# A change to a kernel

A Trainium2 kernel in raw Bass. Each change is traced through the code before it is run; then its result is given, and at the end why.

## The inputs

From the reference program:

~~~python
D_MODEL = 1024
BATCH = 1
SEQ = 2048
DEPTH = 1
CHUNK = 64
N_META = 16
D_MIX = 2 * D_MODEL
SB_WIDTH = D_MIX // 2
SB_HEAD_DIM = 64
SB_HEADS = SB_WIDTH // SB_HEAD_DIM
SB_QBLOCK = 128
SSD_WIDTH = D_MIX - SB_WIDTH
SSD_HEAD_DIM = 64
SSD_HEADS = SSD_WIDTH // SSD_HEAD_DIM
SSD_GROUPS = 2
SSD_HEADS_PER_GROUP = SSD_HEADS // SSD_GROUPS
SSD_STATE = 128
SSD_CONV = 4
SSD_XBC = SSD_WIDTH + 2 * SSD_GROUPS * SSD_STATE
IN_WIDTHS = (SB_WIDTH, SB_WIDTH, SB_WIDTH, SB_WIDTH, SSD_WIDTH, SSD_XBC, SSD_HEADS)
D_IN = sum(IN_WIDTHS)
EPS = 1e-5
DT_MIN = 1e-3
DT_MAX = 1e-1
kernel_name = "hybrid_stickbreak_ssd_block"
_drawn_inputs = setup_inputs
def setup_inputs(seed: int = 0) -> dict:
    key = jax.random.key(seed)
    ks = jax.random.split(key, 13)
    nrm = jax.random.normal
    x = nrm(ks[0], (BATCH, SEQ, D_MODEL), jnp.float32)
    meta_tokens = nrm(ks[1], (N_META, D_MODEL), jnp.float32)
    norm_w = 1.0 + 0.02 * nrm(ks[2], (DEPTH, D_MODEL), jnp.float32)
    w_in = nrm(ks[3], (DEPTH, D_MODEL, D_IN), jnp.float32) * D_MODEL ** -0.5
    conv_w = nrm(ks[4], (DEPTH, SSD_CONV, SSD_XBC), jnp.float32) * SSD_CONV ** -0.5
    conv_b = 0.02 * nrm(ks[5], (DEPTH, SSD_XBC), jnp.float32)
    dt0 = jnp.exp(jax.random.uniform(ks[6], (DEPTH, SSD_HEADS), jnp.float32,
                                     minval=math.log(DT_MIN), maxval=math.log(DT_MAX)))
    dt_bias = dt0 + jnp.log(-jnp.expm1(-dt0))
    a_log = jnp.log(jax.random.uniform(ks[7], (DEPTH, SSD_HEADS), jnp.float32, minval=1.0, maxval=16.0))
    d_skip = 1.0 + 0.1 * nrm(ks[8], (DEPTH, SSD_HEADS), jnp.float32)
    sb_norm_w = 1.0 + 0.02 * nrm(ks[9], (DEPTH, SB_WIDTH), jnp.float32)
    ssd_norm_w = 1.0 + 0.02 * nrm(ks[10], (DEPTH, SSD_WIDTH), jnp.float32)
    w_out = nrm(ks[11], (DEPTH, D_MIX, D_MODEL), jnp.float32) * D_MIX ** -0.5
    final_norm_w = 1.0 + 0.02 * nrm(ks[12], (D_MODEL,), jnp.float32)
    return {"x": x, "meta_tokens": meta_tokens, "norm_w": norm_w, "w_in": w_in,
            "conv_w": conv_w, "conv_b": conv_b, "dt_bias": dt_bias, "a_log": a_log,
            "d_skip": d_skip, "sb_norm_w": sb_norm_w, "ssd_norm_w": ssd_norm_w,
            "w_out": w_out, "final_norm_w": final_norm_w}
def setup_inputs(seed=0):
    import zlib
    import numpy as np
    out = dict(_drawn_inputs(seed))
    spreads = {}
    factors = {'meta_tokens': 2.964,
     'conv_b': 3.799,
     'sb_norm_w': 5.717,
     'ssd_norm_w': 5.745,
     'final_norm_w': 2.892}
    for name, (base, spread) in spreads.items():
        noise = np.random.default_rng([zlib.crc32(name.encode()), seed]).standard_normal(out[name].shape)
        drawn = base * np.exp(spread * noise) if base else spread * noise
        out[name] = jnp.asarray(drawn.astype(out[name].dtype))
    for name, factor in factors.items():
        out[name] = (out[name] * factor).astype(out[name].dtype)
    return out
~~~

## The kernel

This version passes the check below. Parts that the changes do not touch are left out, as marked.

~~~python
from contextlib import ExitStack
import concourse.bass as bass
from concourse import mybir
ALU = mybir.AluOpType
ACT = mybir.ActivationFunctionType
F32 = mybir.dt.float32
F32R = mybir.dt.float32r
BF16 = mybir.dt.bfloat16
P = 128
D = 1024
KB = D // P
SEQ = 2048
META = 16
T = META + SEQ
NT = SEQ // P
W = 512
NW = SEQ // W
HEAD = 64
HEADS = 16
PAIRS = HEADS // 2
STATE = 128
GROUPS = 2
HPG = HEADS // GROUPS
SPANS = 2 * HPG + 2
CONV = 4
XBC = D + 2 * GROUPS * STATE
XB = XBC // P
EPS = 1e-5
START = 4
MB = 2 * KB
Q_SCALE = HEAD ** -0.5
NEVER = -(2.0 ** 100)
class Memory:
    past = []
# ... lines 35 to 45 stand in the diff
        if self.at_once:
            Memory.clear(self.nc)
# ... lines 48 to 53 left out
    def sbuf(self, name, shape, dt=F32):
        return self.ctx.enter_context(self.nc.sbuf_tensor(name, shape, dt))
    def psum(self, name, shape, dt=F32):
        return self.ctx.enter_context(self.nc.psum_tensor(name, shape, dt))
    def sem(self, name):
        self.semaphores.append(self.nc.alloc_semaphore(name))
        return self.semaphores[-1]
    def sems(self, name, n):
        return [self.sem(f"{name}_{i}") for i in range(n)]
    def adopt(self, early):
        self.semaphores.extend(early.semaphores)
class Early:
    def __init__(self, nc, ctx):
        self.nc, self.ctx, self.semaphores = nc, ctx, []
    def sbuf(self, name, shape, dt=F32):
        return self.ctx.enter_context(self.nc.sbuf_tensor(name, shape, dt))
    def sem(self, name):
        self.semaphores.append(self.nc.alloc_semaphore(name))
# ... lines 72 to 77 stand in the diff
    def __init__(self, nc, ctx, norm_w, w_dt, dt_rows):
        self.norm_w, self.w_dt, self.dt_rows = norm_w, w_dt, dt_rows
        def sbuf(name, shape, dt=F32):
            return ctx.enter_context(nc.sbuf_tensor(name, shape, dt))
        self.half = sbuf("f_half", [P, 2, KB, W])
        self.meta_u = sbuf("f_meta_u", [P, KB, 2 * META])
        self.ident = sbuf("f_ident", [P, P])
        self.fold = sbuf("f_fold", [P, META])
        self.nw = sbuf("f_nw", [P, KB])
        self.power = sbuf("f_power", [P, 1])
        self.wd = sbuf("f_wd", [P, KB, 2 * META])
        self.dt_bias = sbuf("f_dt_bias", [P, HEADS])
        self.rate = sbuf("f_rate", [P, HEADS])
def front_stage(nc, x, meta, w_pairs, conv_wb, front, dt_tok, scratch):
# ... lines 92 to 100 left out
    UNITS = len(KIND)
# ... lines 102 to 105 left out
    RING, OUTS = 4, 8
    HALF = W
    TILE = META + W
    LEAD = CONV
# ... lines 110 to 142 left out
    def place(n, c):
        return ORDER[kind(n)].index(c)
# ... lines 145 to 159 left out
    def conv_steps():
        done, count = {}, 0
# ... lines 162 to 170 left out
    with ExitStack() as ctx:
        m_ = Memory(nc, ctx, at_once=True)
        half, meta_u, ident, fold, nw, power, wd = (front.half, front.meta_u, front.ident, front.fold, front.nw,
# ... lines 174 to 184 left out
        ring = m_.sbuf("f_out", [P, OUTS * TILE])
# ... lines 186 to 201 left out
        w_loaded = m_.sems("f_w_loaded", 2)
# ... lines 203 to 213 left out
        stored = m_.sems("f_stored", OUTS)
        side_first, side_kept, side_second, side_out = (m_.sem(f"f_side_{n}") for n in ("first", "kept", "second", "out"))
# ... lines 216 to 226 left out
        FIRST_TILES = NT // 2 + 1
        LAST = FIRST_TILES - 1
# ... lines 229 to 298 left out
        def values(n):
# ... lines 300 to 303 left out
        def _(sp):
# ... lines 305 to 314 left out
            def store(n, c):
# ... lines 316 to 325 left out
                first = t0 + (META - lead if name in ("k", "conv") else 0)
# ... lines 327 to 367 left out
        def _(pe):
# ... lines 369 to 378 left out
            def multiply(m):
                n, i = divmod(m, PRODUCTS)
                p, first = n // UNITS, n % UNITS == 0
# ... lines 382 to 396 left out
                hi, lo = l_hi[m % RING], l_lo[m % RING]
# ... lines 398 to 465 left out
            def turn_values(n, c):
# ... lines 467 to 476 left out
                raw = out_tile(n, c, "raw")
# ... lines 478 to 579 left out
                nc.scalar.copy(out_tile(n, 0, "raw")[:, 0:W], bank_x[:, :]).then_inc(v_raw, 1)
# ... lines 581 to 749 left out
        def _(dve):
# ... lines 751 to 757 left out
            def spare_sums(p, i, ks=range(KH)):
                for k in ks:
# ... lines 760 to 762 left out
                    if i == 1:
                        dve.wait_ge(first_weighed, START + (FIRST_TILES if k >= 2 else 8))
                        first, second = b, a
                    elif i == 2 and p:
                        await_right_sum(dve, p, 1, k)
                        dve.wait_ge(act_out, finished(LAST_CONV, CONV_ORDER[-1]))
                        first, second = d, right_source(p, 1, k)
                    elif i == 2:
                        await_right_low(dve, p, 1, k)
                        first, second = d, to
                    elif i == 4:
                        await_right_sum(dve, p, 1, k)
                        dve.wait_ge(side_first, START + 2)
                        first, second = d, b
                    else:
                        await_right_low(dve, p, 2, k)
                        first, second = c, to
# ... lines 780 to 784 left out
                    return out_tile(n, c, "raw")[:, 0:W]
# ... lines 786 to 819 left out
            def tap_step(out, shifted, blk, tap):
# ... lines 821 to 823 left out
                else:
                    dve.wait_ge(conv_step, START + conv_count[0])
                    done = nc.vector.scalar_tensor_tensor(out=out, in0=shifted, scalar=taps[:, blk, tap:tap + 1],
# ... lines 827 to 829 left out
            def convolve(n, c, part):
# ... lines 831 to 834 left out
                if part == 0:
# ... lines 836 to 845 left out
                    if meta_here(n, c % 2):
                        for tap in range(CONV):
                            first = LEAD - CONV + 1 + tap
# ... lines 849 to 866 left out
            def finish_side(n):
                dve.wait_ge(side_second, START + SIDE_AT[n] + 1)
                if SIDE[n] == "dt":
                    done = nc.vector.tensor_tensor(dt_tok[:, DT_TILE[n]:DT_TILE[n] + 4, 0, :],
                                                   side[:, 0:4 * HEADS].rearrange("p (t h) -> p t h", h=HEADS),
                                                   front.dt_bias[:, :].unsqueeze(1).to_broadcast([P, 4, HEADS]), ALU.add)
                elif SIDE[n] == "dt meta":
                    done = nc.vector.tensor_tensor(dt_tok[0:META, 0, 0, :], side[0:META, 0:HEADS],
# ... lines 875 to 1054 left out
class ScanEarly(Early):
    def __init__(self, nc, ctx, scratch, d_cols):
        super().__init__(nc, ctx)
        self.scratch, self.d_cols = scratch, d_cols
        self.upper, self.later = self.sbuf("s_upper", [P, P]), self.sbuf("s_later", [P, P])
        self.ones, self.ident = self.sbuf("s_ones", [P, P]), self.sbuf("s_ident", [P, P])
        self.d_col = self.sbuf("s_d_col", [P, KB])
        self.xc = [self.sbuf(f"s_xc{s}", [P, XB, P]) for s in range(2)]
        self.zt = [self.sbuf(f"s_zt{s}", [P, KB, P]) for s in range(2)]
        self.sums = self.sbuf("s_sums", [P, 3, NT, HEADS])
        self.lag = [self.sbuf(f"s_lag{s}", [P, GROUPS, P], F32R) for s in range(2)]
        self.rise = [self.sbuf(f"s_rise{s}", [P, GROUPS, HPG, P], F32R) for s in range(2)]
        self.rise_loaded = self.sems("s_rise_loaded", 2)
        self.d_loaded, self.filled, self.made = self.sem("d_loaded"), self.sem("s_filled"), self.sem("s_made")
        self.x_loaded, self.bc_loaded, self.zt_loaded = (self.sems(f"{n}_loaded", 2) for n in ("x", "bc", "zt"))
# ... lines 1070 to 1086 left out
    def constants(self, pool):
        nc = self.nc
        for tile in (self.upper, self.later):
            nc.gpsimd.memset(tile[:, :], 1.0).then_inc(self.filled, 1)
        nc.gpsimd.memset(self.ident[:, :], 0.0).then_inc(self.filled, 1)
        nc.gpsimd.memset(self.ones[:, :], 1.0).then_inc(self.made, 1)
        pool.wait_ge(self.filled, START + 3)
        nc.gpsimd.affine_select(out=self.upper[:, :], in_=self.upper[:, :], compare_op=ALU.is_ge, fill=0.0, base=0,
                                pattern=[[1, P]], channel_multiplier=-1).then_inc(self.made, 1)
        nc.gpsimd.affine_select(out=self.later[:, :], in_=self.later[:, :], compare_op=ALU.is_gt, fill=0.0, base=0,
                                pattern=[[-1, P]], channel_multiplier=1).then_inc(self.made, 1)
        nc.gpsimd.affine_select(out=self.ident[:, :], in_=self.ident[:, :], compare_op=ALU.not_equal, fill=1.0,
                                base=0, pattern=[[-1, P]], channel_multiplier=1).then_inc(self.made, 1)
def scan_stage(nc, scratch, dt_tok, state, scan, attention):
    with ExitStack() as ctx:
# ... lines 1102 to 1104 left out
        upper, later, ones, ident, d_col, xc, zt = (scan.upper, scan.later, scan.ones, scan.ident, scan.d_col, scan.xc,
# ... lines 1106 to 1118 left out
        pseg = m.psum("s_pseg", [P, HPG, P])
        pyo, pyd, pst = m.psum("s_pyo", [P, W]), m.psum("s_pyd", [P, W]), m.psum("s_pst", [P, W])
        def per_unit(name):
            return [m.sems(f"{name}{s}", GROUPS) for s in range(2)]
        first_xc = m.sbuf("s0_xc", [P, KB + GROUPS, META])
        first_b = m.sbuf("s0_b", [META, GROUPS, STATE])
        first_decay = m.sbuf("s0_decay", [META, HEADS])
# ... lines 1126 to 1132 stand in the diff
        first_loaded, first_turned, first_decay_ready, first_b_ready = (m.sem(f"s0_{n}") for n in (
            "loaded", "turned", "decay_ready", "b_ready"))
        first_xdt_ready, first_xde_ready, first_summed, first_state = (m.sem(f"s0_{n}") for n in (
            "xdt_ready", "xde_ready", "summed", "state"))
        d_loaded, made, x_loaded, bc_loaded, zt_loaded = scan.d_loaded, scan.made, scan.x_loaded, scan.bc_loaded, scan.zt_loaded
        bc_ready, b_ready, cbm_ready = m.sems("bc_ready", 2), m.sems("b_ready", 2), m.sems("cbm_ready", 2)
# ... lines 1139 to 1144 left out
        stored = m.sems("s_stored", GROUPS)
        m.start()
        block = ctx.enter_context(nc.Block())
        PAIRS_OF_CHUNKS = NT // 2
# ... lines 1149 to 1162 left out
        def pipeline(eng, *stages):
            EACH = 2 * GROUPS
            LAST = PAIRS_OF_CHUNKS - 1
# ... lines 1166 to 1179 left out
        def _(sp):
            def store(s, g, i):
                sp.wait_ge(gated_ready[s][g], i + 1 + START)
                sp.dma_start(scratch["mixed"][KB + g * GB:KB + (g + 1) * GB, :, bass.ds(i * (2 * P) + s * P, P)]
                             .rearrange("b p t -> p b t"), gated[g][:, :, :]).then_inc(stored[g], 16)
# ... lines 1185 to 1227 left out
        def _(pool):
# ... lines 1229 to 1243 left out
            def fade(s, g, i):
                hs = slice(g * HPG, (g + 1) * HPG)
                pool.wait_ge(off_done[s][g], i + 1 + START)
                own = state[:, g, :].rearrange("p (h c) -> p h c", h=HPG)
# ... lines 1248 to 1261 left out
        def _(pe):
# ... lines 1263 to 1286 left out
            def front(s, g, i):
# ... lines 1288 to 1297 left out
                ps, pg, count = before(s, g, i)
# ... lines 1299 to 1318 left out
            def multiply(s, g, i):
                ps, pg, count = before(s, g, i)
# ... lines 1321 to 1368 left out
        def _(dve):
# ... lines 1370 to 1373 left out
            for b, of in enumerate((pyo[:, 0:P], px[:, 0, :])):
                dve.wait_ge(cum_high, START + b + 1)
                nc.vector.tensor_tensor(by_step[1][b][:, :], of, by_step[0][b][:, :].bitcast(F32),
                                        ALU.subtract).then_inc(cum_low, 1)
# ... lines 1378 to 1391 left out
            dve.wait_ge(made, START + 4)
# ... lines 1393 to 1426 left out
def attention_units():
    units = []
    for c in range(NW):
        units += [(c, c, qi) for qi in (0, 1, 2, None, 3)]
        for k in range(c - 1, -1, -1):
# ... lines 1432 to 1444 stand in the diff
        self.ident16 = self.sbuf("a_ident16", [P, P], BF16)
        self.since = [self.sbuf(f"a_since{one}", [P, P], BF16) for one in range(2)]
        self.zeroed, self.made = self.sem("a_zeroed"), self.sem("a_made")
        self.k_loaded = [self.sems(f"k_loaded{slot}", 2) for slot in range(2)]
        self.v_loaded = self.sems("v_loaded", 2)
        self.q_loaded, self.gate_loaded = self.sems("q_loaded", 2), self.sems("gate_loaded", 2)
    def load_keys(self, sp, pair, part):
        slot = pair % 2
        t0, t1 = ((0, W + META), (W + META, T))[part]
        for tile, name in ((self.k_high, "k_hi"), (self.k_low, "k_lo")):
            sp.dma_start(tile[slot][:, t0:t1].bitcast(F32),
                         self.scratch[name][pair, :, t0:t1]).then_inc(self.k_loaded[slot][part], 16)
    def load_values(self, sp, pair):
# ... lines 1458 to 1460 left out
        sp.dma_start(self.v[slot][0:META, NT, :],
                     self.scratch["v"][SEQ:T, pair * P:(pair + 1) * P]).then_inc(self.v_loaded[slot], 16)
    def load_queries(self, sp, ch):
        pair, c, r = ch // NW, ch % NW, ch % 2
        for tile, name in ((self.q_high, "q_hi"), (self.q_low, "q_lo")):
            sp.dma_start(tile[r][:, :].bitcast(F32),
                         self.scratch[name][pair, :, c * W:(c + 1) * W]).then_inc(self.q_loaded[r], 16)
    def load_gate(self, sp, ch):
        pair, c, r = ch // NW, ch % NW, ch % 2
        sp.dma_start(self.gate[r][:, :], self.scratch["gate"][pair, :, c * W:(c + 1) * W]).then_inc(self.gate_loaded[r], 16)
    def constants(self, pool):
        nc = self.nc
        for tile in (self.ident, self.ident16, *self.since):
            nc.gpsimd.memset(tile[:, :], 0.0).then_inc(self.zeroed, 1)
        pool.wait_ge(self.zeroed, 4)
        for tile in (self.ident, self.ident16):
            nc.gpsimd.affine_select(out=tile[:, :], in_=tile[:, :], compare_op=ALU.not_equal, fill=1.0, base=0,
                                    pattern=[[-1, P]], channel_multiplier=1).then_inc(self.made, 1)
        for one in range(2):
            nc.gpsimd.affine_select(out=self.since[one][:, :], in_=self.since[one][:, :], compare_op=ALU.is_gt, fill=1.0,
                                    base=-one, pattern=[[1, P]], channel_multiplier=-1).then_inc(self.made, 1)
def attention_stage(nc, scratch, early, late):
    UNITS = attention_units()
    U = len(UNITS)
    N = PAIRS * U
    CH = PAIRS * NW
    QB = W // P
    KEEPS, RS, AS, ATS = 3, 6, 10, 3
# ... lines 1489 to 1513 left out
    BY_REAL = [n for n in range(N) if not is_tail(n)]
    def side(n):
        return REAL[n]
    def group(n):
        c, k, _ = unit(n)
        first = next(x for x in range(n, -2, -1) if x < 0 or (chunk_of(x), unit(x)[1]) != (chunk_of(n), k)) + 1
        return first, QB + 1 if c == k else QB
    GROUP = [group(n) for n in range(N)]
    def member(n, qi):
        first, count = GROUP[n]
# ... lines 1524 to 1535 left out
    EVACS = {engine: [sum((on_act(x // 2, x % 2)) == (engine == "act") for x in range(y)) for y in range(2 * N + 1)]
             for engine in ("act", "dve")}
    def last_of_chunk(ch):
        return max(n for n in range(ch // NW * U, (ch // NW + 1) * U) if chunk_of(n) == ch)
    LAST = [last_of_chunk(ch) for ch in range(CH)]
    with ExitStack() as ctx:
        m_ = Memory(nc, ctx)
        def ring(name, n, shape, dt=F32):
            return [m_.sbuf(f"a_{name}{r}", list(shape), dt) for r in range(n)]
        m_.adopt(early)
        k_high, k_low, q_high, q_low, v, gate = early.k_high, early.k_low, early.q_high, early.q_low, early.v, early.gate
# ... lines 1547 to 1553 stand in the diff
        turn = [m_.psum(f"a_turn{h}", [P, W]) for h in range(2)]
        o = m_.psum("a_o", [P, W])
        floor_words = m_.psum("a_floor", [P, W])
        floor = floor_words[:, :].bitcast(BF16)
# ... lines 1558 to 1564 stand in the diff
        turned = m_.sems("a_turned", 2)
        wt_act, wt_dve = m_.sem("wt_act"), m_.sem("wt_dve")
        applied, out_ready = m_.sem("applied"), m_.sem("out_ready")
        m_.start()
        block = ctx.enter_context(nc.Block())
# ... lines 1570 to 1575 left out
        def _(sp):
# ... lines 1577 to 1582 left out
            for ch in range(CH):
                pair, c = ch // NW, ch % NW
                if ch + 2 < CH:
                    sp.wait_ge(z_ready, START + LAST[ch] + 1)
                    early.load_queries(sp, ch + 2)
                if c == NW - 1 and pair + 2 < PAIRS:
                    sp.wait_ge(z_ready, START + LAST[ch] + 1)
                    for part in range(2):
                        early.load_keys(sp, pair + 2, part)
                sp.wait_ge(out_ready, START + ch + 1)
                sp.dma_start(scratch["mixed"][pair, :, c * W:(c + 1) * W], out[ch % 2][:, :]).then_inc(stored[ch % 2], 16)
                if ch + 2 < CH:
                    early.load_gate(sp, ch + 2)
# ... lines 1596 to 1612 stand in the diff
                c, k, qi = unit(n)
                pair, ch = n // U, chunk_of(n)
                slot, qb = pair % 2, QB - 1 if qi is None else qi
                if n == 0 or chunk_of(n - 1) != ch:
                    pe.wait_ge(q_loaded[ch % 2], START + 32 * (ch // 2 + 1))
# ... lines 1618 to 1630 left out
                mm.then_inc(z_ready, 1)
            def turn_block(m):
                first, count = GROUP[m]
# ... lines 1634 to 1646 left out
            def apply(m):
                b, j, first_q, rows = block_of(m)
                pair, ch = m // U, chunk_of(m)
                first = m == 0 or chunk_of(m - 1) != ch
                if first:
                    if ch % NW == 0:
                        pe.wait_ge(v_loaded[pair % 2], START + 32 * (pair // 2 + 1))
                    if ch >= 1:
                        pe.wait_ge(out_ready, START + ch)
# ... lines 1656 to 1661 left out
                mm.then_inc(applied, 1)
            pe.wait_ge(made, START + 4)
# ... lines 1664 to 1680 left out
        def _(act):
            nc.scalar.preload_act_table_set("sigmoid_and_others")
            def sigmoids(n):
                tn = width(n)
                lo = W + 1 if is_tail(n) else 0
                act.wait_ge(z_ready, START + n + 1)
# ... lines 1687 to 1712 left out
        def _(dve):
# ... lines 1714 to 1737 left out
                        mm.then_inc(scanned, 1)
            def gated(ch):
# ... lines 1740 to 1746 stand in the diff
                    scan(n, 0)
                if 0 <= n - LAG < N:
# ... lines 1749 to 1753 left out
                if n - LAG - 1 in LAST:
                    gated(LAST.index(n - LAG - 1))
# ... lines 1756 to 1762 left out
        def _(pool):
# ... lines 1764 to 1768 left out
            def weigh(n):
                r = REAL[n]
                tn = mult_width(n)
                if r >= AS:
                    first, count = GROUP[BY_REAL[r - AS]]
                    for h in range(2):
                        pool.wait_ge(turned[h], START + first + count)
# ... lines 1776 to 1780 left out
                done = nc.gpsimd.tensor_tensor(tile[:, :, 0:tn], beta[r % KEEPS][:, :, 0:tn], rest[r % RS][:, :, 1:tn + 1],
# ... lines 1782 to 1791 left out
            def older(part, first):
                return nc.gpsimd.affine_select(out=part, in_=part, compare_op=ALU.is_gt, fill=0.0, base=-first,
                                               pattern=[[0, 2], [-1, part.shape[2]]], channel_multiplier=1)
            for n in range(N):
                if not is_tail(n):
                    weigh(n)
            late.weigh(pool, 1)
# ... lines 1799 to 1804 stand in the diff
        self.scratch, self.w_out, self.group_w = scratch, w_out, group_w
        self.h = [self.sbuf(f"o_h{s}", [P, D]) for s in range(2)]
        self.y = [self.sbuf(f"o_y{s}", [P, D]) for s in range(2)]
        self.g = [self.sbuf("o_g0", [P, MB, P])]
        self.g_hi, self.g_lo = [self.sbuf("o_g_hi0", [P, MB, P], F32R)], [self.sbuf("o_g_lo0", [P, MB, P], F32R)]
        self.first_hi, self.first_lo = self.sbuf("o_first_hi", [P, D], F32R), self.sbuf("o_first_lo", [P, D], F32R)
        self.sq_sum = [self.sbuf("o_sq_sum0", [P, 2, P])]
# ... lines 1812 to 1831 stand in the diff
                         self.scratch["mixed"][q * KB:(q + 1) * KB, :, bass.ds(i * (2 * P) + s * P, P)]
                         .rearrange("b p t -> p b t")).then_inc(self.g_loaded[s][q], 16)
    def load_first(self, sp):
        self.load_g(sp, 0, 0)
# ... lines 1836 to 1842 left out
    def weight_high(self, act):
        act.wait_ge(self.w_loaded[0], 16)
        self.nc.scalar.activation(self.first_hi[:, :], self.staging[0][:, :], ACT.Copy).then_inc(self.w_high, 1)
    def weight_low(self, dve):
        dve.wait_ge(self.w_high, 1)
        self.nc.vector.tensor_tensor(self.first_lo[:, :], self.staging[0][:, :], self.first_hi[:, :].bitcast(F32),
                                     ALU.subtract).then_inc(self.w_low, 1)
# ... lines 1850 to 1860 left out
    def high(self, act, q):
        act.wait_ge(self.ssd_weighed if q else self.weighed[0], 1)
        self.nc.scalar.activation(self.half_of(self.g_hi[0], q), self.half_of(self.g[0], q),
                                  ACT.Copy).then_inc(self.ssd_high if q else self.g_high[0], 1)
    def low(self, pool, q):
        pool.wait_ge(self.ssd_weighed if q else self.weighed[0], 1)
        pool.wait_ge(self.ssd_high if q else self.g_high[0], 1)
        self.nc.gpsimd.tensor_tensor(self.half_of(self.g_lo[0], q), self.half_of(self.g[0], q),
                                     self.half_of(self.g_hi[0], q).bitcast(F32), ALU.subtract).then_inc(self.ssd_low if q else self.g_low[0], 1)
def output_stage(nc, scratch, x, final_w, out, early):
# ... lines 1871 to 1878 stand in the diff
        early.g_hi.append(m.sbuf("o_g_hi1", [P, MB, P], F32R))
        early.g_lo.append(m.sbuf("o_g_lo1", [P, MB, P], F32R))
# ... lines 1881 to 1888 stand in the diff
        f_var = [m.sbuf(f"o_f_var{s}", [P, 1]) for s in range(2)]
        f_rstd = [m.sbuf(f"o_f_rstd{s}", [P, 1]) for s in range(2)]
        pss = m.psum("o_pss", [P, 2])
# ... lines 1892 to 1901 stand in the diff
            own.append(m.sem(name))
        g_loaded = early.g_loaded
        h_loaded = m.sems("h_loaded", 2)
        squared, reduced = early.squared, early.reduced
        weighed, g_high, g_low = early.weighed, early.g_high, early.g_low
        ssq_ready, var_ready, rstd_ready = m.sems("o_ssq_ready", 2), m.sems("o_var_ready", 2), m.sems("o_rstd_ready", 2)
        acc_ready = [[m.sems(f"o_acc_ready{s}{n}", 2) for n in range(NH)] for s in range(2)]
        half_added = [m.sems(f"half_added{s}", NH) for s in range(2)]
# ... lines 1910 to 1922 stand in the diff
                if not (isinstance(i, int) and i == 0):
                    front(1, i)
# ... lines 1925 to 1931 left out
            body(LOOPS - 1, False)
        @block.sync
# ... lines 1934 to 1948 stand in the diff
                sp.wait_ge(g_low[s], i + 1 + START)
                early.load_g(sp, s, i + 1)
            def step(i, more):
# ... lines 1952 to 1954 left out
                for s in range(2):
                    sp.wait_ge(y_ready[s], i + 1 + START)
                    sp.dma_start(out[0, bass.ds(i * (2 * P) + s * P, P), :], y[s][:, :]).then_inc(stored[s], 16)
                    if more:
                        load_h(s, i + 1)
            with sp.Fori(0, LOOPS - 1) as i:
                step(i, True)
            step(LOOPS - 1, False)
            for s in range(2):
# ... lines 1964 to 1971 stand in the diff
                nc.gpsimd.tensor_tensor(rstd[s][:, :], var[s][:, :], power[:, :], ALU.pow).then_inc(rstd_ready[s], 1)
                pool.wait_ge(f_var_ready[s], i + 1 + START)
                nc.gpsimd.tensor_tensor(f_rstd[s][:, :], f_var[s][:, :], power[:, 0:1], ALU.pow).then_inc(f_rstd_ready[s], 1)
            pipeline(pool, lambda s, i: None, back, lambda: back(0, 0))
        @block.tensor
        def _(pe):
            pe.wait_ge(made, START + 2)
            def sums_of_squares(s, i):
                pe.wait_ge(var_ready[1 - s], i + s + START)
                for q in range(2):
                    pe.wait_ge(reduced[s][q], i + 1 + START)
                    last = nc.tensor.matmul(pss[:, q:q + 1], sq_sum[s][:, q, :], ones[:, :], start=True, stop=True)
# ... lines 1984 to 1990 stand in the diff
                                          stop=(k == (q + 1) * KB - 1 and lhs is g_lo))
                if k == (q + 1) * KB - 1:
                    mm.then_inc(acc_ready[s][n][q], 1)
            def opening():
# ... lines 1995 to 2007 stand in the diff
                for n in range(NH):
# ... lines 2009 to 2015 left out
                    if n == 0:
                        sums_of_squares(s, i)
            pipeline(pe, lambda s, i: None, back, opening)
# ... lines 2019 to 2026 stand in the diff
                    act.wait_ge(reduced[1 - s][q], i + s + START)
                    nc.scalar.activation(squares[q][:, :], g[s][:, q * KB:(q + 1) * KB, :].rearrange("p b t -> p (b t)"),
                                         ACT.Square).then_inc(squared[s][q], 1)
            def high(s, i):
                act.wait_ge(weighed[s], i + 1 + START)
                act.wait_ge(acc_ready[s][NH - 1][1], i + START)
                nc.scalar.activation(g_hi[s][:, :, :], g[s][:, :, :], ACT.Copy).then_inc(g_high[s], 1)
            def front(s, i):
                square(s, i)
                high(s, i)
# ... lines 2037 to 2045 stand in the diff
                act.wait_ge(added[s][NH - 1], i + 1 + START)
                nc.scalar.activation(h[s][:, :], y[s][:, :], ACT.Square,
                                     accum_out=f_ssq[s][:, :]).then_inc(f_ssq_ready[s], 1)
            pipeline(act, front, back, opening)
        @block.vector
# ... lines 2051 to 2058 stand in the diff
                    if q == 0:
                        dve.wait_ge(ssq_ready[s], i + START)
# ... lines 2061 to 2066 left out
            def low(s, i):
                dve.wait_ge(g_high[s], i + 1 + START)
                nc.vector.tensor_tensor(g_lo[s][:, :, :], g[s][:, :, :], g_hi[s][:, :, :].bitcast(F32),
                                        ALU.subtract).then_inc(g_low[s], 1)
            def front(s, i):
                reduce(s, i)
                weigh(s, i)
                low(s, i)
# ... lines 2075 to 2081 stand in the diff
                reduce(1, 0)
            def back(s, i):
                dve.wait_ge(ssq_ready[s], i + 1 + START)
                nc.vector.tensor_scalar(var[s][:, :], pss[:, :], 1.0 / D, EPS, ALU.mult, ALU.add).then_inc(var_ready[s], 1)
                dve.wait_ge(rstd_ready[s], i + 1 + START)
                dve.wait_ge(h_loaded[s], i * 16 + 16 + START)
                dve.wait_ge(stored[s], i * 16 + START)
# ... lines 2089 to 2101 left out
                if isinstance(i, int) and i == 0 and s == 0:
                    dve.wait_ge(fw_loaded, START + 16)
# ... lines 2104 to 2106 left out
def hybrid_block(nc, x, meta, norm_w, w_pairs, w_dt, conv_wb, dt_rows, d_cols, group_w, w_out, final_w, out):
    shapes = {"k_hi": [PAIRS, P, T], "k_lo": [PAIRS, P, T], "q_hi": [PAIRS, P, SEQ], "q_lo": [PAIRS, P, SEQ],
              "cum": [NT, GROUPS, 2, HPG, P], "xbc": [XB, P, T], "gate": [MB, P, SEQ], "v": [T, D], "mixed": [MB, P, SEQ]}
    scratch = {name: nc.dram_tensor(f"scratch_{name}", shape, F32, kind="Internal").ap() for name, shape in shapes.items()}
    with ExitStack() as ctx:
        dt_tok = ctx.enter_context(nc.sbuf_tensor("dt_tok", [P, NT + 1, 2, HEADS], F32))
        with ExitStack() as of_front:
            front = Front(nc, of_front, norm_w, w_dt, dt_rows)
# ... lines 2115 to 2121 stand in the diff
                scan_stage(nc, scratch, dt_tok, state, scan, attention)
            attention_stage(nc, scratch, attention, output)
        output_stage(nc, scratch, x, final_w, out, output)
        Memory.clear(nc)
        nc.all_engine_barrier()
def kernel(x, meta_tokens, norm_w, w_in, conv_w, conv_b, dt_bias, a_log, d_skip, sb_norm_w, ssd_norm_w, w_out,
# ... lines 2128 to 2161 left out
~~~

## The check

Each version is built for the chip and then run in the instruction-level simulator with its race detector on. The run must end, and the outputs must be finite and agree with the reference within bounds. A version can fail by a data race, a semaphore race, a deadlock, NaN or inf, wrong values, a read of memory that it has not written, or a refusal by the build. The simulator fills memory that was never written with NaN and refuses most reads of bytes that still belong to an earlier tile.

## Change 1, to the kernel above

~~~diff
--- before.py
+++ after.py
@@ -35,11 +35,12 @@
     def __init__(self, nc, ctx, at_once=False):
         self.nc, self.ctx, self.semaphores, self.at_once = nc, ctx, [], at_once
         ctx.callback(self.leave)
-    def start(self):
+    def start(self, by_scalar=None, by_vector=None):
         nc = self.nc
         engines = (nc.sync, nc.gpsimd, nc.scalar, nc.vector, nc.tensor)
         for n, sem in enumerate(self.semaphores):
-            engines[n % len(engines)].sem_inc(sem, START)
+            engine = nc.scalar if sem is by_scalar else nc.vector if sem is by_vector else engines[n % len(engines)]
+            engine.sem_inc(sem, START)
         Memory.clear(nc)
     def leave(self):
         Memory.past.extend(self.semaphores)
@@ -72,6 +73,10 @@
         return self.semaphores[-1]
     def sems(self, name, n):
         return [self.sem(f"{name}_{i}") for i in range(n)]
+def over_raw(nc, ctx, name, shape):
+    with nc.sbuf_tensor(f"{name}_raw", shape, F32) as raw:
+        pass
+    return ctx.enter_context(nc.sbuf_tensor(name, shape, F32R)), raw
 def spread(column_block, n):
     return column_block.unsqueeze(2).to_broadcast([column_block.shape[0], column_block.shape[1], n])
 class Front:
@@ -1126,7 +1131,7 @@
         first_xdt, first_xde = m.sbuf("s0_xdt", [META, D]), m.sbuf("s0_xde", [META, D])
         steps = m.sbuf("s0_steps", [P, NT, HEADS])
         by_step = [[m.sbuf(f"s0_by_step{q}{b}", [P, P], F32R) for b in range(2)] for q in range(2)]
-        own = m.sbuf("s0_own", [2 * HPG, HPG, P])
+        own = attention.late.fw[0:2 * HPG, :].rearrange("p (h c) -> p h c", h=HPG)
         steps_ready, cum_done, sums_done, sums_ready, cum_high, cum_low, cum_stored = (m.sem(f"s0_{n}") for n in (
             "steps_ready", "cum_done", "sums_done", "sums_ready", "cum_high", "cum_low", "cum_stored"))
         lag_ones, rise_zero, own_step, own_kept = (m.sem(f"s0_{n}") for n in ("lag_ones", "rise_zero", "own_step", "own_kept"))
@@ -1432,13 +1437,14 @@
             units += [(c, k, qi) for qi in range(W // P)]
     return units
 class AttentionEarly(Early):
-    def __init__(self, nc, ctx, scratch):
+    def __init__(self, nc, ctx, scratch, late):
         super().__init__(nc, ctx)
-        self.scratch = scratch
+        self.scratch, self.late = scratch, late
         def ring(name, n, shape, dt=F32):
             return [self.sbuf(f"a_{name}{r}", list(shape), dt) for r in range(n)]
-        self.k_high, self.k_low = ring("k_high", 2, (P, T), F32R), ring("k_low", 2, (P, T), F32R)
-        self.v = ring("v", 2, (P, NT + 1, P))
+        self.k_high = [late.keys[:, 0, :], self.sbuf("a_k_high1", [P, T], F32R)]
+        self.k_low = [late.keys[:, 1, :], self.sbuf("a_k_low1", [P, T], F32R)]
+        self.v = [late.values, self.sbuf("a_v1", [P, NT + 1, P])]
         self.q_high, self.q_low = ring("q_high", 2, (P, W), F32R), ring("q_low", 2, (P, W), F32R)
         self.gate = ring("gate", 2, (P, W))
         self.ident = self.sbuf("a_ident", [P, P])
@@ -1547,7 +1553,7 @@
         ident, ident16, since = early.ident, early.ident16, early.since
         keep, beta = ring("keep", KEEPS, (P, 2, SIDE)), ring("beta", KEEPS, (P, 2, SIDE))
         rest = ring("rest", RS, (P, 2, SIDE + 1))
-        out = ring("out", 2, (P, W))
+        out = [late.fw[:, r * W:(r + 1) * W] for r in range(2)]
         w = ring("w", AS, (P, 2, SIDE))
         wt = ring("wt", ATS, (P, 2, W))
         z = [m_.psum(f"a_z{r}", [P, 2, W]) for r in range(2)]
@@ -1558,7 +1564,7 @@
         filled, made, floor_ready = m_.sem("a_filled"), early.made, m_.sem("floor_ready")
         FILLED = 2 * RS + 2 * KEEPS
         k_loaded, v_loaded, q_loaded, gate_loaded = early.k_loaded, early.v_loaded, early.q_loaded, early.gate_loaded
-        stored = m_.sems("a_stored", 2)
+        stored = late.mixed
         z_ready, keep_ready, beta_ready = m_.sem("z_ready"), m_.sem("keep_ready"), m_.sem("beta_ready")
         scanned, w_ready, padded = m_.sem("scanned"), m_.sem("w_ready"), m_.sem("padded")
         weighed = m_.sem("a_weighed")
@@ -1596,17 +1602,22 @@
                 if c == NW - 1 and pair + 2 < PAIRS:
                     sp.wait_ge(applied, START + LAST[ch] + 1)
                     early.load_values(sp, pair + 2)
+                if ch == CH - NW:
+                    sp.wait_ge(z_ready, START + LAST[ch - 1] + 1)
+                    for j in range(4, 8):
+                        late.load_weight(sp, j)
+                    sp.wait_ge(applied, START + LAST[ch - 1] + 1)
+                    for j in range(8, 10):
+                        late.load_weight(sp, j)
                 if ch == CH - 2:
                     late.load_weights(sp)
-                    sp.wait_ge(stored[0], START + 16 * (CH - NW) // 2 + 16)
+                    sp.wait_ge(stored[0], 16 * (CH - NW) // 2 + 16)
                     late.load_first(sp)
             sp.wait_ge(late.reduced[0][0], 1)
-            late.load_weight(sp, len(late.staging) - 1)
+            late.load_weight(sp, 3)
             sp.wait_ge(late.w_high, 1)
             sp.wait_ge(late.w_low, 1)
-            late.load_weight(sp, len(late.staging))
-            for r in range(2):
-                sp.wait_ge(stored[r], START + 16 * CH // 2)
+            late.load_weight(sp, 10)
         @block.tensor
         def _(pe):
             def scores(n):
@@ -1740,7 +1751,7 @@
                 dve.wait_ge(applied, START + LAST[ch] + 1)
                 dve.wait_ge(gate_loaded[ch % 2], START + 16 * (ch // 2 + 1))
                 if ch >= 2:
-                    dve.wait_ge(stored[ch % 2], START + 16 * (ch // 2))
+                    dve.wait_ge(stored[ch % 2], 16 * (ch // 2))
                 nc.vector.tensor_tensor(out[ch % 2][:, :], gate[ch % 2][:, :], o[:, :], ALU.mult).then_inc(out_ready, 1)
             for n in range(N + LAG + 2):
                 if n < N and not is_tail(n):
@@ -1799,6 +1810,7 @@
             late.weigh(pool, 0)
             late.low(pool, 1)
             late.low(pool, 0)
+            late.constants(pool)
 class OutputEarly(Early):
     def __init__(self, nc, ctx, scratch, w_out, group_w):
         super().__init__(nc, ctx)
@@ -1812,20 +1824,41 @@
         self.gw = self.sbuf("o_gw", [P, MB])
         self.staging = self.h + self.y
         self.squares = self.staging[-1]
-        self.w_loaded = self.sems("o_w_loaded", len(self.staging))
+        self.keys, self.keys_raw = over_raw(nc, ctx, "o_keys", [P, 2, T])
+        self.values = self.sbuf("o_values", [P, NT + 1, P])
+        self.fw = self.sbuf("o_fw", [P, D])
+        self.ones, self.power = self.sbuf("o_ones", [P, 1]), self.sbuf("o_power", [P, 2])
+        self.made = self.sem("o_made")
+        self.mixed = self.sems("o_mixed", 2)
+        self.w_loaded = self.sems("o_w_loaded", 4)
         self.g_loaded = [self.sems("g_loaded0", 2)]
         self.gw_loaded = self.sem("gw_loaded")
         self.w_high, self.w_low = self.sem("o_w_high"), self.sem("o_w_low")
         self.squared, self.reduced = [self.sems("squared0", 2)], [self.sems("reduced0", 2)]
         self.weighed, self.g_high, self.g_low = self.sems("weighed", 1), self.sems("g_high", 1), self.sems("g_low", 1)
         self.ssd_weighed, self.ssd_high, self.ssd_low = (self.sem(f"ssd_{n}") for n in ("weighed", "high", "low"))
+    def key_block(self, tile, b):
+        return tile[:, b // 2, b % 2 * D:(b % 2 + 1) * D]
+    def raw(self, j):
+        if j < 4:
+            return self.staging[j][:, :]
+        if j < 8:
+            return self.key_block(self.keys_raw, j - 4)
+        if j < 10:
+            return self.values[:, (j - 8) * KB:(j - 7) * KB, :].rearrange("p b c -> p (b c)")
+        return self.staging[0][:, :]
     def load_weight(self, sp, j):
-        r = j % len(self.staging)
-        sp.dma_start(self.staging[r][:, :], self.w_out[:, (j + KB) % MB, :]).then_inc(self.w_loaded[r], 16)
+        sp.dma_start(self.raw(j), self.w_out[:, (j + KB) % MB, :]).then_inc(self.landed(j)[0], 16)
+    def landed(self, j):
+        which, loads = {0: (0, 1), 1: (1, 2), 2: (1, 2), 3: (2, 1), 10: (0, 2)}.get(j, (3, 6))
+        return self.w_loaded[which], 16 * loads
     def load_weights(self, sp):
         sp.dma_start(self.gw[:, :], self.group_w).then_inc(self.gw_loaded, 16)
-        for j in range(len(self.staging) - 1):
+        for j in range(3):
             self.load_weight(sp, j)
+    def constants(self, pool):
+        self.nc.gpsimd.memset(self.ones[:, :], 1.0).then_inc(self.made, 1)
+        self.nc.gpsimd.memset(self.power[:, :], -0.5).then_inc(self.made, 1)
     def load_g(self, sp, s, i):
         for q in (1, 0):
             sp.dma_start(self.g[s][:, q * KB:(q + 1) * KB, :],
@@ -1871,8 +1904,10 @@
     with ExitStack() as ctx:
         m = Memory(nc, ctx)
         NH = D // W
+        IN_PLACE = 11
         later_hi = m.sbuf("o_w_hi", [P, MB - 1, D], F32R)
-        later_lo = m.sbuf("o_w_lo", [P, MB - 1, D], F32R)
+        low_early, low_middle = (m.sbuf(f"o_w_lo_{n}", [P, 3, D], F32R) for n in ("early", "middle"))
+        low_last, raw_last = over_raw(nc, ctx, "o_w_lo_last", [P, MB - IN_PLACE, D])
         m.adopt(early)
         early.g.append(m.sbuf("o_g1", [P, MB, P]))
         g, h, y = early.g, early.h, early.y
@@ -1881,8 +1916,7 @@
         early.sq_sum.append(m.sbuf("o_sq_sum1", [P, 2, P]))
         g_hi, g_lo, sq_sum, gw = early.g_hi, early.g_lo, early.sq_sum, early.gw
         squares = [m.sbuf(f"o_squares{q}", [P, D]) for q in range(2)]
-        fw = m.sbuf("o_fw", [P, D])
-        ones, power = m.sbuf("o_ones", [P, 1]), m.sbuf("o_power", [P, 2])
+        fw, ones, power = early.fw, early.ones, early.power
         var = [m.sbuf(f"o_var{s}", [P, 2]) for s in range(2)]
         rstd = [m.sbuf(f"o_rstd{s}", [P, 2]) for s in range(2)]
         f_ssq = [m.sbuf(f"o_f_ssq{s}", [P, 1]) for s in range(2)]
@@ -1892,10 +1926,8 @@
         left = [[m.psum(f"o_acc{s}0{q}", [P, W]) for q in range(2)] for s in range(2)]
         right = [m.psum(f"o_acc1{q}", [P, W]) for q in range(2)]
         acc = [[left[s], right] for s in range(2)]
-        made, fw_loaded = m.sem("o_made"), m.sem("fw_loaded")
-        staging = early.staging
-        STAGES = len(staging)
-        w_loaded, w_high, w_low = early.w_loaded, early.w_high, early.w_low
+        made, fw_loaded = early.made, m.sem("fw_loaded")
+        w_loaded, w_high, w_low = m.sems("o_w_last", MB - IN_PLACE), early.w_high, early.w_low
         for own, name in ((early.g_loaded, "g_loaded1"), (early.squared, "squared1"), (early.reduced, "reduced1")):
             own.append(m.sems(name, 2))
         for own, name in ((early.weighed, "weighed1"), (early.g_high, "g_high1"), (early.g_low, "g_low1")):
@@ -1910,13 +1942,23 @@
         added = [m.sems(f"added{s}", NH) for s in range(2)]
         f_ssq_ready, f_var_ready, f_rstd_ready = (m.sems(n, 2) for n in ("f_ssq_ready", "f_var_ready", "f_rstd_ready"))
         y_ready, stored = m.sems("y_ready", 2), m.sems("o_stored", 2)
-        m.start()
+        m.start(by_scalar=w_high, by_vector=w_low)
         block = ctx.enter_context(nc.Block())
         LOOPS = NT // 2
         def place(k):
             return (k - KB) % MB
-        def weight(first, later, k):
-            return later[:, place(k) - 1, :] if place(k) else first[:, :]
+        def weight_hi(j):
+            return later_hi[:, j - 1, :] if j else early.first_hi[:, :]
+        def weight_lo(j):
+            if j == 0:
+                return early.first_lo[:, :]
+            if j < 4:
+                return low_early[:, j - 1, :]
+            if j < 8:
+                return early.key_block(early.keys, j - 4)
+            return low_middle[:, j - 8, :] if j < IN_PLACE else low_last[:, j - IN_PLACE, :]
+        def raw(j):
+            return early.raw(j) if j < IN_PLACE else raw_last[:, j - IN_PLACE, :]
         def pipeline(eng, front, back, opening):
             opening()
             def body(i, more):
@@ -1934,15 +1976,15 @@
         def _(sp):
             def load_h(s, i):
                 sp.dma_start(h[s][:, :], x[0, bass.ds(i * (2 * P) + s * P, P), :]).then_inc(h_loaded[s], 16)
-            for j in range(STAGES + 1, MB + 2):
-                if j == MB - 6:
-                    early.load_g(sp, 1, 0)
-                sp.wait_ge(w_high, j - STAGES + 1 + START)
-                sp.wait_ge(w_low, j - STAGES + 1 + START)
-                if j < MB:
-                    early.load_weight(sp, j)
-                else:
-                    load_h(j - MB, 0)
+            for r in range(2):
+                sp.wait_ge(early.mixed[r], START + 16 * PAIRS * NW // 2)
+            early.load_g(sp, 1, 0)
+            for j in range(IN_PLACE, MB):
+                sp.dma_start(raw(j), early.w_out[:, (j + KB) % MB, :]).then_inc(w_loaded[j - IN_PLACE], 16)
+            for s, j in ((1, 1), (0, IN_PLACE - 1)):
+                sp.wait_ge(w_high, j + 1 + START)
+                sp.wait_ge(w_low, j + 1 + START)
+                load_h(s, 0)
             sp.dma_start(fw[:, :], final_w.to_broadcast([P, D])).then_inc(fw_loaded, 16)
             def reload_g(s, i):
                 sp.wait_ge(g_high[s], i + 1 + START)
@@ -1964,8 +2006,6 @@
                 sp.wait_ge(stored[s], 16 * LOOPS + START)
         @block.gpsimd
         def _(pool):
-            nc.gpsimd.memset(ones[:, :], 1.0).then_inc(made, 1)
-            nc.gpsimd.memset(power[:, :], -0.5).then_inc(made, 1)
             pool.wait_ge(made, START + 2)
             def back(s, i):
                 pool.wait_ge(var_ready[s], i + 1 + START)
@@ -1984,7 +2024,7 @@
                 last.then_inc(ssq_ready[s], 1)
             def product(s, n, q, k):
                 cols = slice(n * W, (n + 1) * W)
-                hi, lo = weight(early.first_hi, later_hi, k), weight(early.first_lo, later_lo, k)
+                hi, lo = weight_hi(place(k)), weight_lo(place(k))
                 for lhs, rhs in ((g_hi, hi), (g_hi, lo), (g_lo, hi)):
                     mm = nc.tensor.matmul(acc[s][n][q][:, :], lhs[s][:, k, :], rhs[:, cols],
                                           start=(k == q * KB and lhs is g_hi and rhs is hi),
@@ -1995,13 +2035,14 @@
                 pe.wait_ge(g_high[0], START + 1)
                 pe.wait_ge(early.ssd_low, START + 1)
                 pe.wait_ge(g_low[0], START + 1)
-                sums_of_squares(0, 0)
                 for q in (1, 0):
                     for k in range(q * KB, (q + 1) * KB):
                         pe.wait_ge(w_high, place(k) + 1 + START)
                         pe.wait_ge(w_low, place(k) + 1 + START)
                         for n in range(NH):
                             product(0, n, q, k)
+                    if q == 1:
+                        sums_of_squares(0, 0)
             def back(s, i):
                 pe.wait_ge(g_high[s], i + 1 + START)
                 pe.wait_ge(g_low[s], i + 1 + START)
@@ -2019,8 +2060,12 @@
         @block.scalar
         def _(act):
             def weight_high(j):
-                act.wait_ge(w_loaded[j % STAGES], 16 * (j // STAGES + 1) + START)
-                nc.scalar.activation(later_hi[:, j - 1, :], staging[j % STAGES][:, :], ACT.Copy).then_inc(w_high, 1)
+                if j < IN_PLACE:
+                    landed, count = early.landed(j)
+                    act.wait_ge(landed, count + START)
+                else:
+                    act.wait_ge(w_loaded[j - IN_PLACE], 16 + START)
+                nc.scalar.activation(weight_hi(j), raw(j), ACT.Copy).then_inc(w_high, 1)
             def square(s, i):
                 for q in range(2):
                     act.wait_ge(g_loaded[s][q], i * 16 + 16 + START)
@@ -2037,9 +2082,9 @@
             def opening():
                 for j in range(1, MB):
                     weight_high(j)
-                    if j == MB - 5:
+                    if j == MB - 7:
                         square(1, 0)
-                    if j == MB - 3:
+                    if j == MB - 4:
                         high(1, 0)
                 back(0, 0)
             def back(s, i):
@@ -2051,8 +2096,7 @@
         def _(dve):
             def weight_low(j):
                 dve.wait_ge(w_high, j + 1 + START)
-                nc.vector.tensor_tensor(later_lo[:, j - 1, :], staging[j % STAGES][:, :], later_hi[:, j - 1, :].bitcast(F32),
-                                        ALU.subtract).then_inc(w_low, 1)
+                nc.vector.tensor_tensor(weight_lo(j), raw(j), weight_hi(j).bitcast(F32), ALU.subtract).then_inc(w_low, 1)
             def reduce(s, i):
                 for q in range(2):
                     dve.wait_ge(squared[s][q], i + 1 + START)
@@ -2075,7 +2119,7 @@
             def opening():
                 for j in range(1, MB):
                     weight_low(j)
-                    if j == MB - 4:
+                    if j == MB - 6:
                         weigh(1, 0)
                 low(1, 0)
                 back(0, 0)
@@ -2115,7 +2159,7 @@
             front_stage(nc, x, meta, w_pairs, conv_wb, front, dt_tok, scratch)
         output = OutputEarly(nc, ctx, scratch, w_out, group_w)
         with ExitStack() as of_attention:
-            attention = AttentionEarly(nc, of_attention, scratch)
+            attention = AttentionEarly(nc, of_attention, scratch, output)
             with ExitStack() as of_scan:
                 scan = ScanEarly(nc, of_scan, scratch, d_cols)
                 state = of_scan.enter_context(nc.sbuf_tensor("state", [P, GROUPS, W], F32))
~~~

### Trace

1. The diff, hunk by hunk.
   - `Memory.start` can put the START of two semaphores on the scalar and vector engines.
   - `over_raw` allocates and frees an F32 tensor, then allocates an F32R tensor of the same shape.
   - The scan's `own` becomes 16 partitions of `late.fw`.
   - `AttentionEarly` takes slot 0 of K and V from `late.keys` and `late.values`.
   - Attention's `out` becomes halves of `late.fw`; `stored` becomes `late.mixed`, without START.
   - The sync queue loads weights 4 to 9 from ch 28 on, then 3 and 10; the closing `stored` waits go.
   - Pool runs `late.constants`.
   - `OutputEarly` gains keys, values, fw, ones, power, `made`, `mixed`, `raw` and `landed`.
   - The output stage splits the low weights into three tensors, has five `o_w_last` semaphores and new load code, and moves `sums_of_squares(0, 0)`, `square`, `high` and `weigh`.

2. Space. Per partition, `OutputEarly` holds 16384 (h, y) + 8192 + 16384 (g, hi, lo) + 8192 + 1024 + 64 + 16512 (keys) + 8704 (values) + 4096 (fw) + 12 = 79564 bytes. The output stage adds 61440 + 24576 + 20480 + 8192 + 16384 + 1024 + 8192, about 140350 with the small tiles. With `dt_tok` at 2176 the total is about 222090. The Trainium skill gives 224 KiB active and about 208 KiB (212992) after descriptor scratch. The old output stage already needed about 213260, so the build's limit cannot be 212992. The old attention stage gives a better bound: early tiles 64000, `OutputEarly` 50240, `dt_tok` 2176, `out` 4096, `wt` 12288, and with `SIDE` at least 512 the rings need 24576 + 24624 + 40960. That is 222960, and it built. The new output total is below it. Attention swaps equal sizes (16512, 8704, 4096) and grows by about 12 bytes; the scan loses 4096 and gains 4096. No overflow is shown.

3. Are slot 0 keys free when weights 4 to 7 land on them? CH is 32, so `ch == CH - NW` is ch 28, the first chunk of pair 7, which uses slot 1. The wait is `z_ready, START + LAST[27] + 1`. Chunks ascend within a pair, so `LAST[27]` is the last unit of pair 6 and every slot 0 score is done. `pair + 2 < PAIRS` is false for pair 6, so no key load returns to slot 0. Values wait on `applied` at the same unit. Closed by those two waits.

4. Shapes of `raw`. Keys are [P, 2, 2064]; `key_block` reaches column 2048 at most. Values blocks are 0:8 and 8:16 of 17, each 1024 contiguous elements. j = 10 uses `staging[0]`, issued after `w_high` and `w_low` reach 1, so weight 0 has been read by both engines. j = 3 goes over the square scratch after `reduced[0][0]`, the same buffer and wait as before.

5. Can a load wait pass early by sharing a semaphore? `landed`: j = 0 waits 16 of `w_loaded[0]`, and the second load there comes only after it; j = 10 waits 32 + START, the whole total. j = 1, 2 wait 32 of two loads; j = 3 waits 16; j = 4 to 9 wait 96 of six loads. Each is a full total, so partial counts cannot meet it. The five last loads each have their own semaphore.

6. `mixed`. Attention never adopts it, so its counts start at 0: DVE waits `16 * (ch // 2)`, and sync waits 16*28//2 + 16 = 240, the fifteenth store of slot 0 (ch 28). Store 30 is in flight then, and could its partial increments fill the count? DVE waited for 240 before writing `out` for ch 30, and sync waited on `out_ready` for it, so store 28 had landed. Output adopts the pair and waits START + 256, every increment there is. A START of 4 added while the last DMA lands does no harm.

7. The removed closing waits guarded reuse of `out` and reads of `mixed`. `out` now lies in `fw`, which outlives attention. The `fw` load and `load_g(1, 0)` both follow the two `early.mixed` waits on the same sync queue. `load_first` needs only columns 0 to 127, last written at ch 28. Closed.

8. START on `w_high`. Scalar can run up to fifteen weights without waiting for consumers, so a START from another engine might come late and `START + 1` be met by weight increments. `w_high` was entry 7 (scalar) and `w_low` entry 8 (vector); they are now 10 and 11, which would be sync and gpsimd. `by_scalar` and `by_vector` restore the incrementing engine. `made` needs 2 + 4, its total. `g_high`, `reduced` and `weighed` advance only through waits that themselves need START.

9. In-place lows. For j = 4 to 7 and 11 to 15, DVE writes `weight_lo(j)` over `raw(j)` after `w_high >= j + 1 + START`, so scalar has read it; DVE's own in and out coincide element by element. PE waits for `w_low`. Every F32R byte that PE reads was written under the F32R name, and every raw read follows a DMA write under the raw name. Address equality rests on the allocator reusing just-freed space of the same size. The Trainium skill does not say; nothing printed contradicts it.

10. Index ranges: `low_early` 0 to 2 for j 1 to 3, `low_middle` 0 to 2 for j 8 to 10, `low_last` 0 to 4 for j 11 to 15, `later_hi` 0 to 14. All are in range.

11. h and y. `load_h(1, 0)` overwrites `staging[1]` after weight 1 is done on both engines (`j + 1` = 2). `load_h(0, 0)` overwrites `staging[0]` after weight 10 (11). y lies on raw 2 and 3, written by DVE in `back`, after all its `weight_low` calls, which waited for scalar.

12. Deadlock in the output opening? Scalar runs weights 1 to 9, `square(1, 0)`, 10 to 12, `high(1, 0)`, 13 to 15. `square` needs `g_loaded[1]`, loaded before any weight wait on sync, and `reduced[0]` at 1 + START, done in attention. DVE runs weights up to 10, then `weigh(1, 0)`; scalar is past `square` by then. `high` needs that `weigh`, which beyond `square` needs only `w_high` 11. PE's moved `sums_of_squares(0, 0)` waits `var_ready[1] >= START` and `reduced[0]`, both available; its consumer is DVE's later `back(0, 0)`. Weights 0 to 7 need nothing from PE. No cycle closes.

13. Scan's `own`: 16 × 1024 floats rearranged to (8, 128), the old shape. `out` is first written in the attention stage, after the scan whose work through `own` feeds scan itself. Its lines are left out, but the indexing shape is unchanged.

14. Constants: Pool memsets `ones` and `power` in attention; PE and Pool both wait `made, START + 2` before use. Those bytes belong to `OutputEarly`, not a freed tile.

15. Weighing: no fault was found. The riskiest access is the weight load over slot 0 keys in attention with lows written in place, closed by the `z_ready` wait at `LAST[27]` and `w_high >= j + 1 + START`. The remaining doubt is how the freed raw handles are treated. The forecast is a pass.

Verdict before the run: it passes the check (chance of passing: 80 in 100).

### Result

The version passed the check. It also gave the right result on a Trainium2 chip.

## Why change 1 passed

A near version failed with a semaphore race:

~~~text
SemaphoreRace: Activation (I-30947) increments semaphore 110:o_w_high from 8 to 9 and is not ordered after PE (I-30270)'s wait for it >= 5, which can be met by SP (I-30076) (incremented it to 5) and also by this update: on hardware the wait may pass after either.
~~~

From that version to this one:

~~~diff
--- before.py
+++ after.py
@@ -36,9 +36,10 @@
         self.nc, self.ctx, self.semaphores, self.at_once = nc, ctx, [], at_once
         ctx.callback(self.leave)
-    def start(self):
+    def start(self, by_scalar=None, by_vector=None):
         nc = self.nc
         engines = (nc.sync, nc.gpsimd, nc.scalar, nc.vector, nc.tensor)
         for n, sem in enumerate(self.semaphores):
-            engines[n % len(engines)].sem_inc(sem, START)
+            engine = nc.scalar if sem is by_scalar else nc.vector if sem is by_vector else engines[n % len(engines)]
+            engine.sem_inc(sem, START)
         Memory.clear(nc)
     def leave(self):
@@ -1942,5 +1943,5 @@
         f_ssq_ready, f_var_ready, f_rstd_ready = (m.sems(n, 2) for n in ("f_ssq_ready", "f_var_ready", "f_rstd_ready"))
         y_ready, stored = m.sems("y_ready", 2), m.sems("o_stored", 2)
-        m.start()
+        m.start(by_scalar=w_high, by_vector=w_low)
         block = ctx.enter_context(nc.Block())
         LOOPS = NT // 2
~~~

The riskiest point is who adds START to `w_high`. Attention leaves it at 1, START makes it 5, and the PE's first weight wait is `pe.wait_ge(w_high, place(k) + 1 + START)`, which is 5 for `place(k)` 0.

`Memory.start` picked the engine by list position, `engines[n % len(engines)]`. Before the change `w_high` was entry 7 and `w_low` entry 8, so scalar and vector. The added `made`, `mixed` and unchanged count of four `w_loaded` move them to 10 and 11: sync and gpsimd.

The near version shows the result: SP took `o_w_high` to 5, while the Activation update from 8 to 9, scalar's fourth in that stage, would, with the three before it, take 1 to 5 if SP's came late. Two increments can then meet one wait, which the message calls a semaphore race; that rule comes from the message.

`m.start(by_scalar=w_high, by_vector=w_low)` puts START back on the engine that later increments each one, ahead of those increments in its program. In the kernel before the change only the list positions did this. `w_low` on gpsimd has the same shape; that case alone was not run.

The run on the chip also gave the right result.

The trace in hindsight. The forecast was right. Step 8 decided it: it recounted entries 7 and 8 against 10 and 11 and named the engines, which the near version's SP increment confirms.

Step 8 is false in "Scalar can run up to fifteen weights without waiting for consumers": `if j == MB - 4: high(1, 0)` waits on `weighed[s]`, which DVE raises after weight 10, so twelve is the most. The fourth increment already suffices for the race.

Step 12's "needs only `w_high` 11" for `weigh` rests on left-out lines, as step 13 does for the users of `own`. Step 2's bound guessed `SIDE`; step 9 guessed the allocator's address reuse. The pass settles that this build had room and that the overlays give right values here.

To carry over. When a change adds or reorders semaphores in a list whose position picks the engine doing the initial increment, recount each index modulo the engine count and check that any semaphore whose producer runs ahead still gets START from that producer, or that the producer's increments are otherwise ordered after START, or that every wait on it asks for the full total, START included.
